# A change to a kernel

A Trainium2 kernel in raw Bass. Each change is traced through the code before it is run; then its result is given, and at the end why.

## The inputs

From the reference program:

~~~python
D_MODEL = 1024
BATCH = 1
SEQ = 256
DEPTH = 1
A_HEADS = 8
A_KV_HEADS = 2
A_HEAD_DIM = 64
IDX_HEADS = 8
IDX_DIM = 64
TOPK_MAX = 256
B_HEADS = 8
B_HEAD_DIM = 64
A_WIDTH = A_HEADS * A_HEAD_DIM
B_WIDTH = B_HEADS * B_HEAD_DIM
MIX_WIDTH = A_WIDTH + B_WIDTH
A_KV_WIDTH = A_KV_HEADS * A_HEAD_DIM
IDX_Q_WIDTH = IDX_HEADS * IDX_DIM
IN_SPLITS = (A_WIDTH, A_KV_WIDTH, A_KV_WIDTH, IDX_Q_WIDTH, IDX_DIM, IDX_HEADS,
             B_WIDTH, B_WIDTH, B_WIDTH, B_HEADS)
IN_COLS = sum(IN_SPLITS)
Q_BLOCK = 128
N_GROUPS = 4
EXPERTS_PER_GROUP = 8
N_EXPERTS = N_GROUPS * EXPERTS_PER_GROUP
TOPK_EXPERT = 2
D_FF_EXPERT = D_MODEL // 4
N_MOD = 6
EPS = 1e-6
HG_HEADS = 4
HG_KDIM = 128
HG_VDIM = 128
HG_WIDTH = HG_HEADS * HG_KDIM
CHUNK = 32
LRU_WIDTH = 512
LRU_BLOCKS = 8
LRU_BLOCK_DIM = LRU_WIDTH // LRU_BLOCKS
CONV_WIDTH = 4
LRU_C = 8.0
D_MIX = HG_WIDTH + LRU_WIDTH
D_IN = 4 * HG_WIDTH + 2 * LRU_WIDTH
D_FF = -(-8 * D_MODEL // (3 * 256)) * 256
def setup_inputs(seed=0):
    out = dict(first_inputs(seed))
    for name, value in second_inputs(seed + 1).items():
        if name != "x":
            out[name + "_2"] = value
    return out
def setup_inputs(seed=0):
    import zlib
    import numpy as np
    out = dict(_drawn_inputs(seed))
    spreads = {}
    factors = {'g_mix': 2.753,
     'g_out_a': 8.0,
     'g_out_b': 8.0,
     'g_ffn': 7.174,
     'b_group': 8.0,
     'b_router': 8.0,
     'g_final': 15.637,
     'mix_norm_w_2': 3.579,
     'hg_norm_w_2': 24.143,
     'lru_ba_2': 55.975,
     'lru_bx_2': 40.81,
     'ffn_norm_w_2': 13.013,
     'final_norm_w_2': 7.468,
     'conv_b_2': 5.985}
    for name, (base, spread) in spreads.items():
        noise = np.random.default_rng([zlib.crc32(name.encode()), seed]).standard_normal(out[name].shape)
        drawn = base * np.exp(spread * noise) if base else spread * noise
        out[name] = __import__('jax').numpy.asarray(drawn.astype(out[name].dtype))
    for name, factor in factors.items():
        out[name] = (out[name] * factor).astype(out[name].dtype)
    return out
~~~

## The kernel

This version passes the check below. Parts that the changes do not touch are left out, as marked.

~~~python
from contextlib import ExitStack
import concourse.bass as bass
from concourse import mybir
F32 = mybir.dt.float32
I32 = mybir.dt.int32
U32 = mybir.dt.uint32
ALU = mybir.AluOpType
ACT = mybir.ActivationFunctionType
AX = mybir.AxisListType
ENG = mybir.EngineType
P = 128
L = 256
BLK = L // P
D = 1024
KT = D // P
# ... lines 16 to 23 left out
EXPERTS = GROUPS * PER_GROUP
FE = 256
PAIRS = 2 * L
WIN = 64
WINDOWS = PAIRS // WIN
TEAMS = EXPERTS // 2
COLS = PAIRS + WIN
# ... lines 31 to 51 left out
FFN_N = -(-FT // FFN_STEP)
DOWN_STEP = 6
DOWN_N = -(-FT // DOWN_STEP)
HOMES = SLOTS + 2
LATE = ([("expert", e, 4 if e % HOMES == HOMES - 1 else 2) for e in range(EXPERTS)]
        + [("in2", c, 2) for c in range(4)]
        + [("out2", c, 1) for c in range(2)] + [("ffn", c, 2) for c in range(FFN_N)]
        + [("down", c, 1) for c in range(DOWN_N)])
NUMBER = {(kind, c): n for n, (kind, c, _) in enumerate(LATE)}
ADA0_OWN = ("scale 0", "scale 3", "scale 5", "scale 7", "shift 5")
XT_BANK = (2, 3, 1, 5)
STD = {"tok": 1, "b": 2, "a": 3, 3: 4, 2: 5, 4: 6, 6: 7}
SSQ = {"b": 1, "a": 2, 3: 3, 2: 4, 4: 5, 6: 6}
SUMS = {"b": 1, "a": 2, "g": 3, "x": 4, "ffn": 5, "out": 6}
SIGMOID = {"f": 1, "q": 2, "gelu": 3, "g": 4}
FOR_ACT = {"last_diff": 1, "half_power": 2, "gelu_in": 3}
SQUARED = {2: 0, 4: 2, 6: 4}
SCALED = {3: 0, 2: KT, 4: 2 * KT, 5: 3 * KT}
GROUP_COLS = 8
FIRST_TILES = 6
ROUTE_COLS = GROUP_COLS + EXPERTS
ORDER = ([("ada0", 0, 3, 0), ("ada0", 3, 2, 1), ("ada0", 7, 1, 2), ("in", 0, 1, 3), ("ada", 0, 1, 0), ("in", 1, 1, 1), ("in", 2, 2, 2), ("ada", 1, 1, 0), ("in", 3, 2, 3),
          ("ada", 2, 1, 1), ("ada", 3, 1, 0), ("in", 4, 1, 2), ("ada", 4, 1, 1), ("ada", 5, 1, 0),
          ("out", 0, 1, 1), ("out", 1, 1, 3)]
         + [(kind, c, dmas, n % HOMES if kind == "expert" else (n + 2) % SLOTS) for n, (kind, c, dmas) in enumerate(LATE)])
SLOT, ARRIVED = {}, {}
_counts = [0] * HOMES
for _kind, _c, _dmas, _slot in ORDER:
    _counts[_slot] += 16 * _dmas
    SLOT[_kind, _c], ARRIVED[_kind, _c] = _slot, _counts[_slot]
DOWN_THERE = {e: 16 * (e // HOMES + 1) for e in range(EXPERTS)}
JOINED = (0, 1, 4, 5, 2, 3, 6, 7)
LAST_IN = [max(e for e in range(EXPERTS) if e % HOMES == s) for s in range(SLOTS)]
PA_ROWS = {}
PB_ROWS = {}
for _rows, _list in ((PA_ROWS, [("c", 8), ("b_ada", 48), ("g_mix", 8), ("g_ffn", 8), ("g_final", 8)]),
                     (PB_ROWS, [("g_out_a", 4), ("g_out_b", 4), ("mix2", 8), ("ffn2", 8), ("final2", 8),
                                ("lb0", 4), ("lb1", 4), ("hg_norm", 1), ("conv_w", 16), ("conv_b", 4),
                                ("lru_ba", 4), ("lru_bx", 4), ("lru_a", 4)])):
    _at = 0
    for _name, _k in _list:
        _rows[_name] = (_at, _at + _k)
        _at += _k
PA_N = 80
N_CONST, N_PAR_A, N_PAR, N_WR = 11, 5, 16, 5
PB_N = 73
class Count:
    def __init__(self):
        self.n = 0
    def up(self, k=1):
        self.n += k
        return self.n
def build(nc, x, c, w_ada, b_ada, g_mix, w_in, b_forget, g_out_a, g_out_b, w_out, g_ffn, w_group,
          b_group, w_router, b_router, w_gate, w_up, w_down, g_final, mix_norm_w_2, w_in_2, hg_lb_2,
          hg_norm_w_2, conv_w_2, conv_b_2, lru_wa_2, lru_ba_2, lru_wx_2, lru_bx_2, lru_a_2, w_out_2,
          ffn_norm_w_2, w_gate_up_2, w_down_2, final_norm_w_2, out):
    with ExitStack() as ctx:
        def sb(name, shape, dt=F32):
            return ctx.enter_context(nc.sbuf_tensor(name, shape, dt))
        def sem(name):
            return ctx.enter_context(nc.semaphore(name))
        ring = sb("ring", [P, SLOTS, SLOT_F])
        xT = sb("xT", [P, KT, L])
        hs = sb("hs", [P, 2, KT, L])
        hT, sq = hs[:, 0], hs[:, 1]
        mixT = sb("mixT", [P, KT, L])
        tok = sb("tok", [P, BLK, D])
        ident = sb("ident", [P, P])
# ... lines 120 to 129 left out
        wins_i = sb("wins_i", [1, WINDOWS, TEAMS], I32)
# ... lines 131 to 175 left out
        xw = cut(4608, 2 * KT, WIN).rearrange("p (u k) n -> p u k n", u=2)
# ... lines 177 to 183 left out
        put = cut(8192, 2 * BLK, 2, WIN).rearrange("p (u b) h r -> p u b h r", u=2)
        put_two = cut(14240, BLK, 2, WIN)
        own_rows = sb("own_rows", [P, WINDOWS, TEAMS])[:]
        turned = cut(10240, 2, 512)
        put_both = cut(8192, 2 * BLK, 3, WIN).rearrange("p (u b) h r -> p u b h r", u=2)
        act_turned = cut(10240, 2, FE)
        put_turned = ((cut(10752, L), cut(11008, L)), (cut(8960, L), cut(13312, L)))
        y_low = (cut(9216, 512), rstd[:].rearrange("p a t -> p (a t)"))
        y_high = (cut(9728, 512), cut(14752, 512))
# ... lines 193 to 228 left out
        even_rows, odd_rows, all_rows = ident[:, 0:P:2 * Q], ident[:, Q:P:2 * Q], ident[:, 0:P:Q]
# ... lines 230 to 273 left out
        team_n = piece(304, TEAMS)
        first_n = piece(320, TEAMS)
# ... lines 276 to 288 left out
        ps = ctx.enter_context(nc.psum_tensor("ps", [P, 8, 512], F32))
# ... lines 290 to 306 left out
        sq_ready = sem("sq_ready")
# ... lines 308 to 324 left out
        htr_done, htr_taken_a = sem("htr_done"), sem("htr_taken_a")
# ... lines 326 to 333 left out
        put_done, put_taken, last_halves = sem("put_done"), sem("put_taken"), sem("last_halves")
        w_y_done, w_comb_done = sem("w_y_done"), sem("w_comb_done")
        comb_done, comb_taken = sem("comb_done"), sem("comb_taken")
# ... lines 337 to 349 left out
        raw_ready, sums_ready, u2_first = sem("raw_ready"), sem("sums_ready"), sem("u2_first")
        mix2_ready = sem("mix2_ready")
        ffn_done, ffn_silu, ffn_taken = sem("ffn_done"), sem("ffn_silu"), sem("ffn_taken")
        down_done, down_taken = sem("down_done"), sem("down_taken")
# ... lines 354 to 359 left out
        def ada_columns(c):
            n, m = ada_width(c) // P, ADA_AT[c] // P
            return slice(384 + 6 * c, 384 + 6 * c + n), slice(m, m + n)
# ... lines 363 to 377 left out
        def _(sp):
# ... lines 379 to 475 left out
            sp.wait_ge(htr_done, 2)
# ... lines 477 to 481 left out
            for team in range(HOMES // 2, TEAMS):
                sp.wait_ge(gate_up_used, team - HOMES // 2 + 1)
                if team == TEAMS - 1:
# ... lines 485 to 530 left out
        def _(pool):
            step = Count()
            pool.memset(ident[:], 0.0).then_inc(pool_step, 1)
            pool.memset(ones[:], 1.0).then_inc(consts_ready, 1)
            pool.wait_ge(pool_step, step.up(1))
            pool.affine_select(out=ident[:], in_=ident[:], compare_op=ALU.not_equal, fill=1.0, base=0,
# ... lines 537 to 590 left out
            for g, w in enumerate((lru_wa_2, lru_wx_2)):
                for odd in range(2):
                    q = slice(64 * odd, 64 * odd + 64)
# ... lines 594 to 596 left out
        def _(pe):
# ... lines 598 to 605 left out
            for q in range(4):
                for k in (2 * q, 2 * q + 1):
                    for b in range(BLK):
                        at = (k % 2) * L + b * P
                        last = pe.transpose(ps[:, XT_BANK[q], at:at + P], tok[:, b, k * P:(k + 1) * P], ident[:])
                last.then_inc(xT_tr, 1)
                if q == 1:
                    pe.wait_ge(par_a_there, 16 * N_PAR_A)
                    pe.transpose(ps[:, 7, 0:PA_N], hT[0:PA_N, 0, 0:P], ident[0:PA_N, 0:PA_N]).then_inc(par_tr, 1)
            def quarters(bank, lhsT, rhs, first=False, last=False):
                n = rhs.shape[1] // 4
                for g in range(4):
                    mm = pe.matmul(ps[Q * g:Q * g + Q, bank, 0:n], lhsT=lhsT, rhs=rhs[:, n * g:n * g + n], start=first,
                                   stop=last, skip_group_check=True)
# ... lines 620 to 639 left out
            for b in range(BLK):
                pe.wait_ge(xn_ready, b + 1)
                for k in range(KT):
                    at = (k % 2) * L + b * P
                    pe.transpose(ps[:, 4 + k // 2, at:at + P], xn[:, b, k * P:(k + 1) * P], ident[:])
# ... lines 645 to 670 left out
            def ada_cols(c):
# ... lines 672 to 682 left out
                if c == 3:
                    pe.wait_ge(wr_there, 16 * N_WR)
                    pe.wait_ge(pad_ready, 1)
                    pe.transpose(ps[0:KT, 7, 0:P], mod[:, 24:32], ident[:])
# ... lines 687 to 700 left out
            def features(ch, lo, n=P, first=False):
                w = weights("in", ch, KT, IN_WIDTH[ch])
                o = bank_of_unit()
                for k in range(KT):
                    if first:
                        pe.wait_ge(h0_v if k // 2 % 2 else h0_a, k // 4 * 2 + k % 2 + 1)
                    last = pe.matmul(o[0:n, 0:L], lhsT=w[:, k, lo:lo + n], rhs=hT[:, k, :], start=k == 0, stop=k == KT - 1)
                last.then_inc(tile_ready, 1)
            def tokens(ch, lo, n, blocks, forget_at=None):
                w = weights("in", ch, KT, IN_WIDTH[ch])
                o = bank_of_unit()
                for i, b in enumerate(blocks):
                    for k in range(KT):
                        last = pe.matmul(o[:, i * n:(i + 1) * n], lhsT=hT[:, k, b * P:(b + 1) * P],
# ... lines 715 to 720 left out
            def dots(j, done):
                if done:
                    pe.wait_ge(dots_taken, 2 * done)
                for qb, keys, o in ((slice(0, P), slice(0, P), slice(0, P)), (slice(P, L), slice(0, L), slice(P, NK))):
                    for half in range(2):
                        q = slice(64 * half, 64 * half + 64)
# ... lines 727 to 735 left out
            for b in range(BLK):
                last = pe.transpose(ps[:, 6, 8 * b:8 * b + 8], kI[64:72, b * P:(b + 1) * P], ident[64:72, 64:72])
# ... lines 738 to 747 left out
            pe.transpose(ps[:, 6, 384:384 + PB_N], mixT[0:PB_N, 0, 0:P], ident[0:PB_N, 0:PB_N]).then_inc(par_tr, 1)
# ... lines 749 to 766 left out
            for q in (slice(0, HEADS), slice(64, 64 + HEADS)):
# ... lines 768 to 771 left out
            def pair(p, half):
                q = slice(64 * half, 64 * half + 64)
# ... lines 774 to 778 left out
            def logits_of(p):
# ... lines 780 to 783 left out
                for o, qb, keys in ((slice(0, P), 0, slice(0, P)), (slice(P, NK), 1, slice(0, L))):
# ... lines 785 to 788 left out
                    if p < 4:
                        for half in range(2):
                            q = slice(64 * half, 64 * half + 64)
# ... lines 792 to 794 left out
            def turn_probs(p):
                for half in range(2):
# ... lines 797 to 799 left out
                    for s in range(3):
                        last = pe.transpose(ps[:, 4 + half, s * P:(s + 1) * P], prob[:, half, s * P:(s + 1) * P], ident[:])
                    last.then_inc(pt_done, 1)
            def values(p):
# ... lines 804 to 806 left out
                for b, o in ((0, slice(0, L)), (1, slice(P, L))):
# ... lines 808 to 860 left out
            pe.wait_ge(sums_ready, SUMS["b"])
# ... lines 862 to 870 left out
            def out_b(m):
                w = weights("out", m // 4, KT, 512)
                for k in range(4, KT):
                    last = pe.matmul(ps[:, m // 2, (m % 2) * L:(m % 2 + 1) * L], lhsT=w[:, k, (m % 4) * P:(m % 4 + 1) * P],
                                     rhs=mixT[:, k, :], start=m % 2 == 0 and k == 4, stop=k == KT - 1,
                                     skip_group_check=True)
                if m % 2:
                    last.then_inc(ob_done, 1)
            def out_a(m):
                w = weights("out", m // 4, KT, 512)
                for k in range(4):
                    last = pe.matmul(ps[:, 4 + m // 2, (m % 2) * L:(m % 2 + 1) * L],
                                     lhsT=w[:, k, (m % 4) * P:(m % 4 + 1) * P], rhs=mixT[:, k, :],
                                     start=m % 2 == 0 and k == 0, stop=k == 3, skip_group_check=True)
# ... lines 885 to 901 left out
            def out_part(kind, ch, half, tiles, last_of=None):
                w = weights(kind, ch, KT, 512)
                for m in tiles:
                    o = ps[:, m // 2, (m % 2) * L:(m % 2 + 1) * L]
                    for k in range(4 * half, 4 * half + 4):
                        last = pe.matmul(o, lhsT=w[:, k, (m % 4) * P:(m % 4 + 1) * P], rhs=mixT[:, k, :],
                                         start=last_of is None and m % 2 == 0 and k % 4 == 0,
                                         stop=last_of is not None and k % 4 == 3, skip_group_check=True)
                    if last_of is not None:
                        last.then_inc(mo_done, 1)
                        if m == tiles[-1]:
                            pe.wait_ge(mo_done, last_of)
                            pe.sem_inc(chunk_used, 1)
            pe.wait_ge(std_ready, STD["b"])
            pe.wait_ge(sums_ready, SUMS["a"])
# ... lines 917 to 920 left out
            def route_part(i):
# ... lines 922 to 924 left out
                for k in (2 * i, 2 * i + 1):
                    pe.matmul(ps[0:ROUTE_COLS, 4, 0:L], lhsT=wr[:, k, :], rhs=hT[:, k, :], start=k == 0,
# ... lines 927 to 940 left out
            for b in range(BLK):
                last = pe.transpose(ps[:, 5, b * 65:b * 65 + 65], raw_rows[0:65, b * P:(b + 1) * P], ident[0:65, 0:65])
            last.then_inc(raw_turned, 1)
            for k in range(KT):
                for b in range(BLK):
                    last = pe.transpose(ps[:, 2 * (k // 4) + b, (k % 4) * P:(k % 4 + 1) * P],
                                        hT[:, k, b * P:(b + 1) * P], ident[:])
                if k % 4 == 3:
                    last.then_inc(htr_done, 1)
# ... lines 950 to 957 left out
            pe.matmul(ps[:, 7, 0:64], lhsT=strict[:], rhs=chosen, start=True, stop=False, skip_group_check=True)
            pe.matmul(ps[:, 7, 32:96], lhsT=ones[:], rhs=first, start=False, stop=False, skip_group_check=True)
            pe.matmul(ps[:, 7, 64:96], lhsT=ones[:], rhs=R_chosen[:, 1, :], start=False, stop=True,
                      skip_group_check=True).then_inc(rank_done, 1)
# ... lines 962 to 973 left out
            def gate_up(n, u, first=False, late=False):
                for k in range(KT):
# ... lines 976 to 979 left out
                    for h in range(2):
                        last = pe.matmul(ps[WIN * h:WIN * (h + 1), 0, :].rearrange("p (g n) -> p g n", g=2),
# ... lines 982 to 984 left out
            def turn(u):
                for b in range(BLK):
                    pe.transpose(ps[:, 1, FE + b * P:FE + (b + 1) * P], put[:, u, b].rearrange("p h r -> p (h r)"), ident[:])
                for f in range(2):
                    last = pe.transpose(ps[:, 1, f * P:(f + 1) * P], act_e[:, f * P:(f + 1) * P], ident[:])
                return last
            def down(n, u):
                for h in range(2):
                    pe.wait_ge(down_there[(2 * n + h) % HOMES], DOWN_THERE[2 * n + h])
                for k in range(2):
                    for h in range(2):
                        at = k * P + WIN * h
                        for half in range(2):
                            last = pe.matmul(ps[WIN * half:WIN * (half + 1), 2, :], lhsT=turned[:, u, at:at + WIN],
# ... lines 999 to 1001 left out
            def combine(u, tiles):
                for j in tiles:
                    for half in range(2):
                        q, t = slice(WIN * half, WIN * (half + 1)), j + 4 * half
                        last = pe.matmul(ps[:, 4 + t // 2, (t % 2) * L:(t % 2 + 1) * L], lhsT=y_sb[q, j * P:(j + 1) * P],
                                         rhs=turned[q, u, FE:FE + L], start=False, stop=False, skip_group_check=True)
                return last
            def clear_banks():
                pe.wait_ge(gather_taken_a, 4)
                pe.wait_ge(gather_taken_v, 4)
                for j in range(4):
                    pe.matmul(ps[:, 4 + j, 0:8], lhsT=ones[:], rhs=turned[:, 1, 0:8], start=True, stop=False,
                              skip_group_check=True)
# ... lines 1015 to 1017 left out
            def last_halves_there():
                pe.wait_ge(last_halves, 64)
            def turn_act(n):
                for f in range(2):
                    last = pe.transpose(ps[:, 1, f * P:(f + 1) * P], act_e[:, f * P:(f + 1) * P], ident[:])
                last.then_inc(turn_done, 1)
            def turn_puts(m):
                for high in range(2):
                    for b in range(BLK):
                        last = pe.transpose(ps[:, 3, high * L + b * P:high * L + (b + 1) * P],
                                            put_both[:, m % 2, b, high:high + 2, :].rearrange("p h r -> p (h r)"), ident[:])
                last.then_inc(put_done, 1)
            def down_joined(n):
                u = n % 2
                for h in range(2):
                    pe.wait_ge(down_there[(2 * n + h) % HOMES], DOWN_THERE[2 * n + h])
                for h in range(2):
                    for k in range(2):
                        at = k * P + WIN * h
                        for half in range(2):
                            lo = (half ^ u) * 512
                            last = pe.matmul(ps[WIN * half:WIN * (half + 1), 2, :], lhsT=act_turned[:, u, at:at + WIN],
                                             rhs=expert_down(2 * n + h)[:, k, lo:lo + 512],
                                             start=k == 0 and h == 0, stop=k == 1 and h == 1)
                last.then_inc(chunk_used, 2)
            def combine_joined(m, tiles):
                for t in tiles:
                    y, p = (y_high if t // 4 else y_low)[m % 2], put_turned[m % 2][t // 4]
# ... lines 1046 to 1051 stand in the diff
                weights_there(n)
                gate_up(n, u, late=n == TEAMS - 1).then_inc(gu_done, 1)
                if u:
                    turn_puts(m)
                else:
                    pe.wait_ge(y_taken, 2 * n + 1)
                    pe.wait_ge(put_taken, m)
                    combine_joined(m - 1, JOINED[0:3])
                pe.wait_ge(act_ready, n + 2)
                turn_act(n)
                if n > 1:
                    combine_joined(m - 1, JOINED[5:8] if u else JOINED[3:5])
                pe.wait_ge(y_taken, 2 * n + 1)
                pe.wait_ge(turn_taken, n + 1)
                down_joined(n)
            def second_block():
                unit2 = Count()
                def bank2():
                    u = unit2.up() - 1
                    if u >= 8:
                        pe.wait_ge(u2_taken, u - 3)
                    elif u >= 4:
                        pe.wait_ge(u2_first, u - 3)
                    return ps[:, u % 4, :]
                def features2(ch, lo):
                    w = weights("in2", ch, KT, 768)
                    product(bank2()[:, 0:L], lambda k: w[:, k, lo:lo + P], lambda k: hT[:, k, :]).then_inc(u2_done, 1)
                def chunk2_used(units):
                    pe.wait_ge(u2_done, units)
                    pe.sem_inc(chunk_used, 1)
                chunk_there("in2", 0)
                w = weights("in2", 0, KT, 768)
                for i in range(4):
                    o = bank2()
                    for n, k in enumerate(JOINED):
# ... lines 1087 to 1091 left out
                    if i == 1:
                        pe.wait_ge(sums_ready, SUMS["g"])
                        pe.wait_ge(comb_taken, KT)
                        pe.matmul(ps[:, 5, 0:L], lhsT=ones[:], rhs=sum_gsq, start=True, stop=True).then_inc(ssq_ready, 1)
                    if i == 2:
                        pe.wait_ge(sums_ready, SUMS["x"])
                        pe.matmul(ps[:, 6, 0:L], lhsT=ones[:], rhs=sum_sq, start=True, stop=True).then_inc(ssq_ready, 1)
                o = bank2()
                for k in range(KT):
                    pe.wait_ge(scaled, SCALED[3] + k + 1)
                    last = pe.matmul(o[:, 0:L], lhsT=w[:, k, 512:640], rhs=hT[:, k, :], start=k == 0, stop=k == KT - 1)
# ... lines 1103 to 1121 left out
                for b in range(BLK):
                    product(bank2(), lambda k: hT[:, k, b * P:(b + 1) * P], lambda k: w[:, k, 0:512]).then_inc(u2_done, 1)
                pe.wait_ge(gates_ready, 8)
                pe.wait_ge(ks_ready, 1)
                for b in range(BLK):
                    for h in range(HG):
                        last = pe.transpose(ps[:, 4 + b, h * P:(h + 1) * P], ks[:, h, b * P:(b + 1) * P], ident[:])
# ... lines 1129 to 1131 left out
                for b in range(BLK):
                    t = slice(b * P, (b + 1) * P)
# ... lines 1134 to 1140 left out
                def chunk_states(chunks):
                    for ch in chunks:
                        b, r = divmod(ch, P // CHUNK)
                        rows = slice(CHUNK * r, CHUNK * (r + 1))
                        if ch >= 4:
                            pe.wait_ge(state_ready, ch - 3)
                        for h in range(HG):
                            n = slice(h * P, (h + 1) * P)
# ... lines 1149 to 1163 left out
                for h in range(HG):
                    n = slice(h * P, (h + 1) * P)
                    o = ps[:, 4 + h // 2, (h % 2) * L:(h % 2 + 1) * L]
                    for b in range(BLK):
                        pe.matmul(o[:, b * P:(b + 1) * P], lhsT=v_[:, b, n], rhs=sc_[:, b, h, :],
                                  start=h % 2 == 0 and b == 0, stop=False, skip_group_check=True)
                    for ch in range(1, CHUNKS):
                        t = slice(ch * CHUNK, (ch + 1) * CHUNK)
                        last = pe.matmul(o[:, t], lhsT=state(ch)[:, n], rhs=raw_q[:, h, t], start=False,
                                         stop=ch == CHUNKS - 1, skip_group_check=True)
# ... lines 1174 to 1191 left out
                for t in range(FT):
# ... lines 1193 to 1195 left out
                        chunk_there("ffn", ch)
                    w = weights("ffn", ch, KT, 2 * n * P)
                    if t >= 4:
                        pe.wait_ge(up_scaled, t - 3)
                    else:
                        pe.wait_ge(mo_taken, 2 * KT)
                    for half in range(2):
                        at = (half * n + i) * P
                        for k in range(KT):
                            if t == 0 and half == 0:
                                pe.wait_ge(scaled, SCALED[4] + k + 1)
                            last = pe.matmul(ps[:, t % 4, half * L:(half + 1) * L], lhsT=w[:, k, at:at + P],
                                             rhs=hT[:, k, :], start=k == 0, stop=k == KT - 1)
                    last.then_inc(ffn_done, 1)
                    if t == 1:
                        pe.wait_ge(sums_ready, SUMS["ffn"])
                        pe.matmul(ps[:, 6, 0:L], lhsT=ones[:], rhs=sq[:, 0, :], start=True, stop=True).then_inc(ssq_ready, 1)
                    if i == 0 and t:
                        pe.wait_ge(ffn_done, t)
                        pe.sem_inc(chunk_used, 1)
                    if t == FT - 1:
                        pe.wait_ge(ffn_done, FT)
                        pe.sem_inc(chunk_used, 1)
                def down_product(t, j, last=False):
                    ch, i = divmod(t, DOWN_STEP)
                    w = weights("down", ch, min(DOWN_STEP, FT - ch * DOWN_STEP), D)
                    return pe.matmul(ps[:, 4 + j // 2, (j % 2) * L:(j % 2 + 1) * L], lhsT=w[:, i, j * P:(j + 1) * P],
                                     rhs=ffn[:, t, :], start=t == 0 and j % 2 == 0, stop=t == FT - 1, skip_group_check=True)
# ... lines 1224 to 1230 stand in the diff
                        chunk_there("down", t // DOWN_STEP)
                    pe.wait_ge(ffn_taken, t + 1)
                    for j in range(KT):
                        last = down_product(t, j)
                    if t % DOWN_STEP == DOWN_STEP - 1:
                        last.then_inc(chunk_used, 1)
                chunk_there("down", DOWN_N - 1)
                pe.wait_ge(ffn_taken, FT)
                for i in range(4):
                    for t in range(first_late, FT):
                        for j in (2 * i, 2 * i + 1):
                            last = down_product(t, j)
                    last.then_inc(down_done, 1)
# ... lines 1244 to 1258 stand in the diff
            with pe.If(too_many < 1):
                gather()
                weights_there(0)
                gate_up(0, 0, first=True).then_inc(gu_done, 1)
                clear_banks()
                pe.wait_ge(act_ready, 2)
                turn_act(0)
                pe.wait_ge(turn_taken, 1)
# ... lines 1267 to 1276 stand in the diff
                clear_banks()
                for team in range(TEAMS):
                    weights_there(team)
                    if team == TEAMS - 1:
                        last_halves_there()
                    with pe.Fori(0, WINDOWS) as w:
                        n = w + team * WINDOWS
                        pe.wait_ge(windows_copied, n + 1)
                        gate_up(team, 0).then_inc(gu_done, 1)
                        pe.wait_ge(act_ready, n + 2)
                        turn(0).then_inc(turn_done, 1)
                        pe.wait_ge(turn_taken, n + 1)
                        down(team, 0).then_inc(w_y_done, 1)
                        pe.wait_ge(y_taken, n + 2)
                        combine(0, range(4)).then_inc(w_comb_done, 1)
                    pe.wait_ge(w_comb_done, (team + 1) * WINDOWS)
                    pe.sem_inc(gate_up_used, 1)
                    pe.sem_inc(chunk_used, 2)
                pe.sem_inc(comb_done, 4)
                second_block()
        @block.scalar
        def _(act):
            def rows(tile, names, name):
                lo, hi = names[name]
                return hT[lo:hi, tile, 0:P]
            def rows_b(name):
                lo, hi = PB_ROWS[name]
                return mixT[lo:hi, 0, 0:P]
            for name, v in (("c", c[0]), ("b_ada", b_ada[0]), ("g_mix", g_mix[0]), ("g_ffn", g_ffn[0]),
                            ("g_final", g_final)):
                act.dma_start(rows(0, PA_ROWS, name), v.rearrange("(k p) -> k p", p=P)).then_inc(par_a_there, 16)
            def load_par_b(*names):
                for name, v in names:
                    act.dma_start(rows_b(name), v.rearrange("(k p) -> k p", p=P)).then_inc(par_there, 16)
            def std_of(i, n, bank=6, parts=1):
                act.wait_ge(ssq_ready, SSQ[i])
                act.activation(rstd[:].rearrange("p a t -> p (a t)")[:, 0:parts * L], ps[:, bank, 0:parts * L],
                               ACT.Sqrt, scale=1.0 / n, bias=EPS).then_inc(std_ready, 1)
            act.wait_ge(x_there, 16)
            for b in range(BLK):
                act.activation(xn[:, b, :], tok[:, b, :], ACT.Square, accum_out=tok_ssq[:, b:b + 1]).then_inc(act_step, 1)
            act.wait_ge(par_taken, 1)
            act.activation(silu_c[:], parA[:, 0:KT], ACT.Silu).then_inc(silu_c_ready, 1)
            act.wait_ge(act_step, BLK)
            act.activation(tok_std, tok_ssq, ACT.Sqrt, scale=1.0 / D, bias=EPS).then_inc(std_ready, 1)
            act.wait_ge(tok_rstd_ready, 1)
            for b in range(BLK):
                act.activation(xn[:, b, :], tok[:, b, :], ACT.Copy, scale=tok_std[:, b:b + 1]).then_inc(xn_ready, 1)
            for q in range(3):
                act.wait_ge(xT_tr, q + 1)
# ... lines 1327 to 1332 left out
            for k in (0, 1, 4, 5):
                act.activation(hT[:, k, :], ps[:, 4 + k // 2, (k % 2) * L:(k % 2 + 1) * L], ACT.Identity, bias=mod[:, k:k + 1],
# ... lines 1335 to 1451 left out
            for i in range(4):
                for k in (2 * i, 2 * i + 1):
                    act.wait_ge(mo_taken, k + 1)
                    act.activation(hT[:, k, :], xT[:, k, :], ACT.Copy, scale=gains[:, 1, k:k + 1]).then_inc(z_ready, 1)
# ... lines 1456 to 1460 left out
            for i in range(4):
                half, b = divmod(i, 2)
                act.wait_ge(htr_done, half + 1)
# ... lines 1464 to 1485 left out
            def team_act(n, u, fast):
                act.wait_ge(gu_done, n + 1)
                if fast:
                    act.sem_inc(gate_up_used, 1)
# ... lines 1490 to 1497 left out
                if u:
                    act.wait_ge(put_done, m + 1)
                    for high in range(2):
                        last = act.activation(put_turned[m % 2][high], ps[:, 3, high * L:(high + 1) * L], ACT.Copy)
                    last.then_inc(put_taken, 1)
                act.wait_ge(chunk_used, 2 * n + 2)
                act.activation((y_low if u else y_high)[m % 2][WIN:P], ps[WIN:P, 2, :], ACT.Copy).then_inc(y_taken, 1)
            def second_block():
                for n, k in enumerate(JOINED):
                    act.wait_ge(comb_taken, n + 1)
                    act.activation(h_raw[:, k, :], xT[:, k, :], ACT.Copy, scale=gains[:, 0, k:k + 1]).then_inc(raw_ready, 1)
                for half in range(2):
                    tiles = slice(4 * half, 4 * half + 4)
                    act.activation(sq[:, tiles, :], xT[:, tiles, :], ACT.Square).then_inc(sq_ready, 1)
# ... lines 1512 to 1515 left out
                act.sem_inc(u2_taken, 4)
# ... lines 1517 to 1582 left out
                for half in range(2):
                    for k in range(4 * half, 4 * half + 4):
                        g = PB_ROWS["ffn2"][0] + k
                        act.wait_ge(mo_taken, KT + k + 1)
                        act.activation(hT[:, k, :], xT[:, k, :], ACT.Copy, scale=parB[:, g:g + 1]).then_inc(scaled, 1)
                for half in range(2):
                    tiles = slice(4 * half, 4 * half + 4)
                    act.activation(sq[:, tiles, :], xT[:, tiles, :], ACT.Square).then_inc(sq_ready, 1)
# ... lines 1591 to 1595 left out
                for i in range(4):
                    act.wait_ge(down_taken, i + 1)
                    act.activation(sq[:, 2 * i:2 * i + 2, :], xT[:, 2 * i:2 * i + 2, :], ACT.Square).then_inc(sq_ready, 1)
# ... lines 1599 to 1604 left out
            with act.If(too_many < 1):
                take_gathered()
                for n in range(TEAMS):
                    team_act(n, n % 2, True)
                second_block()
            with act.Else():
                take_gathered()
                with act.Fori(0, TEAMS * WINDOWS) as i:
# ... lines 1613 to 1615 left out
        def _(ve):
# ... lines 1617 to 1633 left out
            for q in (slice(0, 64), slice(64, P)):
                ve.tensor_copy(head_row[q], ident[q, q.start:q.start + HEADS].unsqueeze(2).broadcast_to([64, HEADS, P])
# ... lines 1636 to 1653 left out
            for k in (2, 3, 6, 7):
                ve.tensor_scalar(hT[:, k, :], ps[:, 4 + k // 2, (k % 2) * L:(k % 2 + 1) * L], gains[:, 0, k:k + 1], mod[:, k:k + 1], ALU.mult,
                                 ALU.add).then_inc(h0_v, 1)
            def add_bias(c):
                at, m = ada_columns(c)
                ve.wait_ge(ada_done, c + 3)
                if c == 3:
# ... lines 1661 to 1666 left out
                    ve.tensor_reduce(p16, ident[:].rearrange("p (k a) -> p a k", a=16), AX.X, ALU.add).then_inc(dve_step, 1)
# ... lines 1668 to 1683 left out
            keys = (slice(0, P), slice(P, NK))
# ... lines 1685 to 1727 left out
            for q in (slice(0, HEADS), slice(64, 64 + HEADS)):
# ... lines 1729 to 1777 left out
            ve.tensor_tensor(sq[:, 4, :], sq[:, 4, :], sq[:, 5, :], ALU.add).then_inc(sums_ready, 1)
# ... lines 1779 to 1794 left out
            ve.tensor_tensor(sq[:, 0, :], sq[:, 0, :], sq[:, 2, :], ALU.add).then_inc(sums_ready, 1)
# ... lines 1796 to 1876 left out
            ve.tensor_scalar(flag_i[0:1, 0:1], most[0:1, :], float(WIN), None, ALU.is_gt).then_inc(windows_ready, 2)
# ... lines 1878 to 1896 left out
            for w in range(WINDOWS):
                ve.tensor_scalar(wins_i[0:1, w, :], starts_f[0:1, 0:EXPERTS:2], float(w * WIN), float(PAIRS), ALU.add, ALU.min
                                 ).then_inc(dve_step, 1)
            ve.wait_ge(pad_ready, 5)
            ve.tensor_tensor(rank[:, :, 0:EXPERTS].rearrange("p b (q h) -> p b q h", h=2),
                             place.rearrange("p b (q h) -> p b q h", h=2),
                             starts_f[:, 0:EXPERTS:2].unsqueeze(1).unsqueeze(3).broadcast_to([P, BLK, TEAMS, 2]),
# ... lines 1904 to 1907 left out
            ve.tensor_tensor(own_rows, first_n.unsqueeze(1).broadcast_to([P, WINDOWS, TEAMS]),
                             col_no[:, 0:PAIRS:WIN].unsqueeze(2).broadcast_to([P, WINDOWS, TEAMS]), ALU.subtract
                             ).then_inc(dve_step, 1)
            own()
            for q, op in ((slice(0, WIN), ALU.is_gt), (slice(WIN, P), ALU.is_le)):
# ... lines 1913 to 1930 left out
            pair_shape = [P, BLK, 2, WIN]
# ... lines 1932 to 1940 left out
            def put_rows_joined(n):
                rows_equal(n, col_no[:, 0:WIN]).then_inc(dve_step, 1)
# ... lines 1943 to 1945 left out
                mine = put_both[:, n // 2 % 2]
                if n % 2:
                    return ve.tensor_tensor(mine[:, :, 1, :], put_two[:, :, 0, :], put_two[:, :, 1, :], ALU.add)
                return ve.tensor_tensor(mine[:, :, 0:3:2, :], put_two[:, :, 0, :].unsqueeze(2).broadcast_to(pair_shape),
                                        put_two[:, :, 1, :].unsqueeze(2).broadcast_to(pair_shape), ALU.add)
            def copy_window(u, at, tiles=slice(0, KT)):
                return ve.tensor_copy(xw[:, u, tiles, :], xsT[:, tiles, bass.ds(at, WIN)])
            def result():
                ve.tensor_copy(y_sb, ps[:, 2, :]).then_inc(y_taken, 1)
            def load(lo, n):
                return nc.values_load_multi_w_load_instructions(
                    wins_i[:].rearrange("o w e -> o (w e)")[0:1, bass.ds(lo, n)], engines=(ENG.DVE,), min_val=0,
                    max_val=PAIRS)[1]
            put_rows_joined(0).then_inc(dve_step, 1)
            too_many = ve.value_load(flag_i[0:1, 0:1], min_val=0, max_val=1)
            starts = load(0, 2)
            own()
            ve.wait_ge(windows_ready, 2)
            ve.wait_ge(pad_ready, 5)
            ve.sem_inc(y_taken, 1)
            ve.sem_inc(act_ready, 1)
            def take_gathered(tiles):
                for j in tiles:
                    ve.wait_ge(gather_done, j + 2)
                    ve.tensor_scalar(xsT[:, j, 0:PAIRS], ps[:, j, :], shift_q[:, j:j + 1], None, ALU.add
                                     ).then_inc(gather_taken_v, 1)
                ve.wait_ge(gather_taken_v, (tiles[-1] + 1) // 2)
                ve.wait_ge(gather_taken_a, (tiles[-1] + 1) // 2)
            fast_steps = 2 * (TEAMS - 1)
            def second_block():
                for n, j in enumerate(JOINED):
                    ve.wait_ge(comb_done, n // 4 * 2 + 2)
                    ve.scalar_tensor_tensor(xT[:, j, :], ps[:, 4 + j // 2, (j % 2) * L:(j % 2 + 1) * L], mod[:, 40 + j:41 + j], xT[:, j, :], ALU.mult,
                                            ALU.add).then_inc(comb_taken, 1)
                for k in range(KT):
                    if k % 4 == 0:
                        ve.wait_ge(sq_ready, SQUARED[2] + k // 4 + 1)
                    if k == 0:
                        ve.tensor_scalar(sum_gsq, sq[:, 0, :], gsq[:, 0:1], None, ALU.mult).then_inc(dve_step, 1)
                        own()
                    elif k < KT - 1:
                        ve.scalar_tensor_tensor(sum_gsq, sq[:, k, :], gsq[:, k:k + 1], sum_gsq, ALU.mult, ALU.add
                                                ).then_inc(dve_step, 1)
                        own()
                    else:
                        ve.scalar_tensor_tensor(sum_gsq, sq[:, k, :], gsq[:, k:k + 1], sum_gsq, ALU.mult, ALU.add
                                                ).then_inc(sums_ready, 1)
                for n in (4, 2):
                    ve.tensor_tensor(sq[:, 0:n, :], sq[:, 0:n, :], sq[:, n:2 * n, :], ALU.add).then_inc(dve_step, 1)
                    own()
                ve.tensor_tensor(sum_sq, sq[:, 0, :], sq[:, 1, :], ALU.add).then_inc(sums_ready, 1)
                ve.wait_ge(std_ready, STD[3])
                ve.reciprocal(rstd[:, 1, :], rstd[:, 1, :]).then_inc(dve_step, 1)
                own()
                for k in range(KT):
                    ve.scalar_tensor_tensor(hT[:, k, :], xT[:, k, :], gains[:, 0, k:k + 1], rstd[:, 1, :],
                                            ALU.mult, ALU.mult).then_inc(scaled, 1)
                ve.memset(lx[:, :, 1:4], 0.0).then_inc(dve_step, 1)
                for i in range(4):
                    ve.wait_ge(u2_done, i + 1)
                    ve.tensor_tensor(lx[:, i, 4:4 + L], ps[:, i, 0:L], rstd[:, 1, :], ALU.mult).then_inc(u2_first, 1)
                own()
                ve.wait_ge(u2_first, 4)
# ... lines 2009 to 2081 left out
                for ch in range(CHUNKS - 1):
# ... lines 2083 to 2087 left out
                    for h in range(HG):
                        n = slice(h * P, (h + 1) * P)
# ... lines 2090 to 2108 left out
                for i in range(2):
                    h2 = slice(2 * i, 2 * i + 2)
# ... lines 2111 to 2116 left out
                    ve.wait_ge(mo_done, KT + m // 2 * 2 + 2)
                    ve.tensor_tensor(xT[:, m, :], ps[:, m // 2, (m % 2) * L:(m % 2 + 1) * L], xT[:, m, :], ALU.add
                                     ).then_inc(mo_taken, 1)
                ve.wait_ge(sq_ready, SQUARED[4] + 2)
                for n in (4, 2):
                    ve.tensor_tensor(sq[:, 0:n, :], sq[:, 0:n, :], sq[:, n:2 * n, :], ALU.add).then_inc(dve_step, 1)
                    own()
                ve.tensor_tensor(sq[:, 0, :], sq[:, 0, :], sq[:, 1, :], ALU.add).then_inc(sums_ready, 1)
                rstd_of(4)
                for t in range(FT + 1):
                    if t < FT:
                        ve.wait_ge(ffn_done, t + 1)
                        if t >= 2:
                            ve.wait_ge(ffn_taken, t - 1)
                        ve.tensor_tensor(silu_t[:, t % 2, :], ps[:, t % 4, 0:L], rstd[:, 0, :], ALU.mult
                                         ).then_inc(gate_scaled, 1)
                        ve.tensor_tensor(ffn[:, t, :], ps[:, t % 4, L:2 * L], rstd[:, 0, :], ALU.mult
                                         ).then_inc(up_scaled, 1)
                    if t:
                        ve.wait_ge(ffn_silu, t)
                        ve.wait_ge(up_scaled, t)
                        ve.tensor_tensor(ffn[:, t - 1, :], ffn[:, t - 1, :], silu_t[:, (t - 1) % 2, :], ALU.mult
                                         ).then_inc(ffn_taken, 1)
                for i in range(4):
                    ve.wait_ge(down_done, i + 1)
                    ve.tensor_tensor(xT[:, 2 * i:2 * i + 2, :], ps[:, 4 + i, :].rearrange("p (k t) -> p k t", k=2),
                                     xT[:, 2 * i:2 * i + 2, :], ALU.add).then_inc(down_taken, 1)
                    ve.wait_ge(down_taken, i + 1)
# ... lines 2145 to 2153 stand in the diff
                                if k < 5:
                                    own()
# ... lines 2156 to 2161 stand in the diff
            with ve.If(too_many < 1):
                ve.sem_inc(windows_copied, 1)
                take_gathered((1, 3, 5))
                copy_window(0, starts[0], slice(0, FIRST_TILES)).then_inc(first_windows, 1)
                take_gathered((7,))
                copy_window(0, starts[0], slice(FIRST_TILES, KT)).then_inc(first_windows, 1)
                for n in range(TEAMS):
                    ve.wait_ge(silu_done, n + 1)
                    ve.scalar_tensor_tensor(act_e, act_g, own_rows[:, 0, n:n + 1], ps[:, 0, FE:2 * FE], ALU.mult, ALU.mult
                                            ).then_inc(act_ready, 1)
                    if n + 1 < TEAMS:
                        if (n + 1) % 2 == 0:
                            starts = load(n + 1, 2)
                        copy_window((n + 1) % 2, starts[(n + 1) % 2])
                        put_rows_joined(n + 1).then_inc(windows_copied, 1)
                    ve.wait_ge(chunk_used, 2 * n + 2)
                    ve.tensor_copy((y_high if n % 2 else y_low)[n // 2 % 2][0:WIN], ps[0:WIN, 2, :]).then_inc(y_taken, 1)
                joined_steps = step.n
                second_block()
            with ve.Else():
                take_gathered((1, 3, 5, 7))
                for team in range(TEAMS):
                    with ve.Fori(0, WINDOWS) as w:
                        n = w + team * WINDOWS
                        copy_window(0, load(w * TEAMS + team, 1)[0])
                        rows_equal(team, col_no[:, bass.ds(w * WIN, WIN)]).then_inc(rows_found, 1)
                        ve.wait_ge(rows_found, n * 3 + 1)
                        rows_weighted(team).then_inc(rows_found, 1)
# ... lines 2190 to 2192 left out
                        mine = own_rows.rearrange("p w q -> p (w q)")[:, bass.ds(w * TEAMS + team, 1)]
# ... lines 2194 to 2198 left out
                ve.sem_inc(dve_step, fast_steps)
# ... lines 2200 to 2220 left out
~~~

## The check

Each version is built for the chip and then run in the instruction-level simulator with its race detector on. The run must end, and the outputs must be finite and agree with the reference within bounds. A version can fail by a data race, a semaphore race, a deadlock, NaN or inf, wrong values, a read of memory that it has not written, or a refusal by the build. The simulator fills memory that was never written with NaN and refuses most reads of bytes that still belong to an earlier tile.

## Change 1, to the kernel above

~~~diff
--- before.py
+++ after.py
@@ -1046,6 +1046,15 @@
                     last = pe.matmul(ps[:, 4 + t // 2, (t % 2) * L:(t % 2 + 1) * L], lhsT=y[:, (t % 4) * P:(t % 4 + 1) * P],
                                      rhs=p, start=False, stop=False, skip_group_check=True)
                 return last
+            def combine_halves(n, j):
+                m = n // 2 % 2
+                for half in range(2):
+                    q, high = slice(WIN * half, WIN * (half + 1)), half ^ (n % 2)
+                    t = j + 4 * high
+                    last = pe.matmul(ps[:, 4 + t // 2, (t % 2) * L:(t % 2 + 1) * L],
+                                     lhsT=(y_high if high else y_low)[m][q, j * P:(j + 1) * P],
+                                     rhs=put_turned[m][high][q], start=False, stop=False, skip_group_check=True)
+                return last
             def next_team(n):
                 u, m = n % 2, n // 2
                 pe.wait_ge(windows_copied, n + 1)
@@ -1224,7 +1233,8 @@
                 def turn_out(k):
                     pe.wait_ge(scaled, SCALED[5] + k + 1)
                     for b in range(BLK):
-                        pe.transpose(ps[:, 2 * b + k // 4, (k % 4) * P:(k % 4 + 1) * P], hT[:, k, b * P:(b + 1) * P], ident[:])
+                        last = pe.transpose(ps[:, 2 * b + k // 4, (k % 4) * P:(k % 4 + 1) * P], hT[:, k, b * P:(b + 1) * P], ident[:])
+                    return last
                 first_late = (DOWN_N - 1) * DOWN_STEP
                 for t in range(first_late):
                     if t % DOWN_STEP == 0:
@@ -1244,15 +1254,18 @@
                     if i:
                         turn_out(2 * i - 2)
                         turn_out(2 * i - 1)
-                turn_out(6)
-                turn_out(7)
-                pe.wait_ge(sums_ready, SUMS["out"])
-                pe.wait_ge(sq_ready, SQUARED[6] + 4)
                 for k in (0, 6, 7):
+                    if k == 0:
+                        pe.wait_ge(down_taken, 1)
+                        pe.wait_ge(sums_ready, SUMS["out"])
+                    else:
+                        pe.wait_ge(sq_ready, SQUARED[6] + 4)
                     for b in range(BLK):
                         last = pe.matmul(ps[:, 4, b:b + 1], lhsT=sq[:, k, b * P:(b + 1) * P], rhs=ones[:, 0:1],
                                          start=k == 0 and b == 0, stop=k == KT - 1, skip_group_check=True)
                 last.then_inc(ssq_ready, 1)
+                turn_out(6)
+                turn_out(7).then_inc(htr_done, 1)
             pe.wait_ge(windows_ready, 2)
             pe.wait_ge(pad_ready, 5)
             too_many = pe.value_load(flag_i[0:1, 0:1], min_val=0, max_val=1)
@@ -1267,10 +1280,16 @@
                 down_joined(0)
                 for n in range(1, TEAMS):
                     next_team(n)
+                pe.wait_ge(put_taken, TEAMS // 2)
+                for j in range(4):
+                    last = combine_halves(TEAMS - 2, j)
+                last.then_inc(w_comb_done, 1)
+                pe.wait_ge(w_comb_done, 1)
                 pe.wait_ge(y_taken, 2 * TEAMS + 1)
-                pe.wait_ge(put_taken, TEAMS // 2)
-                for half in range(2):
-                    combine_joined(TEAMS // 2 - 1, JOINED[4 * half:4 * half + 4]).then_inc(comb_done, 2)
+                for j in range(4):
+                    last = combine_halves(TEAMS - 1, j)
+                    if j % 2:
+                        last.then_inc(comb_done, 2)
                 second_block()
             with pe.Else():
                 gather()
@@ -2145,9 +2164,9 @@
                     for k in (2 * i, 2 * i + 1):
                         ve.tensor_scalar(hT[:, k, :], xT[:, k, :], par(parB, PB_ROWS, "final2", k), None, ALU.mult
                                          ).then_inc(scaled, 1)
-                    if i:
-                        ve.wait_ge(sq_ready, SQUARED[6] + i)
-                        for k in (2 * i - 2, 2 * i - 1):
+                    if i < 3:
+                        ve.wait_ge(sq_ready, SQUARED[6] + i + 1)
+                        for k in (2 * i, 2 * i + 1):
                             if k:
                                 ve.tensor_tensor(sq[:, 0, :], sq[:, 0, :], sq[:, k, :], ALU.add
                                                  ).then_inc(sums_ready if k == 5 else dve_step, 1)
@@ -2156,6 +2175,7 @@
                 ve.wait_ge(std_ready, STD[6])
                 ve.reciprocal(out_std, out_std).then_inc(tok_rstd_ready, 1)
                 ve.wait_ge(tok_rstd_ready, 2)
+                ve.wait_ge(htr_done, 3)
                 for b in range(BLK):
                     ve.tensor_scalar(tok[:, b, 512:1024], ps[:, 2 * b + 1, :], out_std[:, b:b + 1], None, ALU.mult
                                      ).then_inc(otr_taken_v, 1)
~~~

### Trace

1. Hunks in order.
- `combine_halves(n, j)` is new. It issues 64-row matmuls from `y_low`/`y_high` and `put_turned` into banks 4 to 7.
- `turn_out` now returns its last transpose.
- At the end of `second_block` on PE, the three sum-of-squares products into bank 4 move ahead of `turn_out(6)` and `turn_out(7)`. The first waits on `down_taken` and `sums_ready`, the later ones on `sq_ready`. `htr_done` gains one increment.
- The tail of the fast branch replaces `combine_joined(7, ...)` with halves of team 14, then of team 15. It uses `w_comb_done`, `put_taken`, `y_taken` and `comb_done`.
- VE adds pair i of `sq` in trip i instead of trip i+1.
- VE waits `htr_done` 3 before it reads banks 1 and 3.

2. Does `combine_halves` pick the right rows? `put_rows_joined` writes slots 0 and 2 for even teams and slot 1 for odd teams. `turn_puts` transposes slots 0:2 into low and 1:3 into high. The low rows 0:64 are therefore even and 64:128 odd, while the high rows 0:64 are odd and 64:128 even.
- n=14, m=1: half 0 gives high 0 and `y_low[1][0:64]`; half 1 gives high 1 and `y_high[1][64:128]`.
- VE writes `y_low[1][0:WIN]` for even n, and ACT writes `y_high[1][WIN:P]`. These match.
- n=15: half 0 gives high 1 and `y_high[1][0:64]`; half 1 gives high 0 and `y_low[1][64:128]`. VE and ACT write exactly these for odd n.
- `down_joined` uses `lo = (half ^ u) * 512`, which agrees with this placement.

3. Coverage: for each team, j=0..3 yields t=j and t=j+4, so all eight tiles get both 64-row parts. That sums to the K=128 product of the old call. Pair 6 was finished by `JOINED[0:3]` and `JOINED[3:5]` at team 14 and `JOINED[5:8]` at team 15, wherever u selects them: at team 14 `combine_joined(m - 1, ...)` has m=7, so it is pair 6 with [0:3] and [3:5]; at team 15 it is pair 6 with [5:8]. Pair 7 is therefore added only in the tail, once.

4. Are team 14's results there without the `y_taken` 33 wait? `next_team(15)` has `pe.wait_ge(y_taken, 2 * n + 1)`, which is 31. The seed increment is 1, and teams 0 to 14 give 30. Team 15's copies need `chunk_used` 32, raised only by `down_joined(15)` after that wait. The 31 can thus be met only by the intended increments. `put_taken` 8 arrives from ACT at n=15, before ACT's own `chunk_used` wait; its input `put_done` 8 comes from `turn_puts(7)`, which PE has already issued. No cycle arises.

5. While PE combines team 14, VE writes `y_high[1][0:64]` and ACT writes `y_low[1][64:128]`. PE reads `y_low[1][0:64]` and `y_high[1][64:128]`, so the partitions are disjoint. The copies read bank 2, whereas PE writes banks 4 to 7.

6. Row tiles: two row tiles may not write one PSUM bank together, as the Trainium skill's PSUM page states.
- Team 14: rows 0:64 write banks 4,4,5,5 and rows 64:128 write banks 6,6,7,7.
- Team 15: rows 0:64 write banks 6,6,7,7 and rows 64:128 write 4,4,5,5.
- The roles swap between teams. Could the last team 14 matmul of rows 0:64 in bank 5 overlap team 15? `last.then_inc(w_comb_done, 1)` followed by `pe.wait_ge(w_comb_done, 1)` separates them. The increment sits on the last matmul, and the skill's TensorE page states that matmuls start and end in program order.
- The full-row combines of pair 6 precede `turn_act(15)` or `down_joined(15)`, with a `y_taken` wait and a `turn_taken` wait between. `turn_taken` 16 follows the transposes issued by `turn_act(15)`, but the [5:8] combines come after those. What then stands between them and the halves is `down_joined(15)`, eight full-row matmuls in bank 2, plus in-order completion. A full-row matmul also occupies both row groups, so it is not a second row tile beside the half one.

7. `w_comb_done` is otherwise raised by PE in the `Else` branch. Only one branch runs, so value 1 in the fast branch has a single source among the printed lines.

8. `comb_done`: the j=1 increment gives 2 after t=0,1,4,5, and j=3 gives 4. VE waits 2 for `JOINED[0:4]` = 0,1,4,5 and 4 for the rest. VE then reads banks 4 and 6 while PE writes 5 and 7. This matches the old split.

9. `y_low[1]` is `rstd`. Its next writer in `second_block`, ACT's square root of sum 3, needs a later PE `ssq_ready` increment, which lands after the combines. Closed.

10. VE final loop. `SQUARED[6]` is 4.
- i=0: waits `sq_ready` 5, which ACT raises after `down_taken` 1. VE has already raised that. Add k=1, then `own()`.
- i=1: waits 6; k=2 and 3 each increment `dve_step` and call `own()`.
- i=2: waits 7; k=4 calls `own()`, and k=5 increments `sums_ready` to 6.
- i=3 adds nothing.
The number of `dve_step` increments stays four, so later counts hold. ACT squares the next pair into other tiles.

11. PE sum products. At k=0, bank 4 was last read by VE's i=0 add, closed by `down_taken` 1. `sums_ready` 6 guarantees the finished `sq[:, 0]`, which nobody writes afterwards. At k=6 and 7 the wait is `sq_ready` 8, ACT's last pair. The flags are unchanged: start only at k=0, b=0, so column 1 overwrites on a cleared bit, then both accumulate. The transposes do not touch bank 4.

12. `turn_out(6)` and `(7)` write columns 256:512 of banks 1 and 3 after `ssq_ready`. Could VE read those banks early? `ve.wait_ge(htr_done, 3)` comes before the copies. Earlier `htr_done` increments are two (k=3 and k=7), so 3 needs the transpose of k=7, b=1, the last of all. Earlier waits for 1 and 2 were satisfied long before. `scaled` 31 and 32 come from VE's i=3 trip, before it waits for `std_ready`, so nothing waits in a ring.

13. ACT's final copies are left out. VE takes `tok[:, b, 512:1024]` from banks 2b+1, leaving banks 0 and 2 as the other half. Those hold tiles 0 to 3, written before `ssq_ready`. An ACT read of banks 0 and 2 is thus ordered and does not meet writes in 1 and 3. The final transposes read `hT`, not `tok`.

14. Both branches call `second_block`, so the `htr_done` change holds in both. Operands are 64-partition slices starting at 0 or 64, as in `combine`, with free sizes 128 and 256. They are legal.

15. Weighing: no fault was found. The riskiest new accesses are the team 15 halves that swap row tiles over the same banks, closed by `pe.wait_ge(w_comb_done, 1)`, and VE's read of banks 1 and 3, closed by `ve.wait_ge(htr_done, 3)`. The residual doubt lies in ACT's unprinted final copies. The forecast is a pass.

Verdict before the run: it passes the check (chance of passing: 87 in 100).

### Result

The version passed the check. It also gave the right result on a Trainium2 chip.

## Why change 1 passed

A near version failed with a data race:

~~~text
PsumBankConflict: PSUM bank conflict (core 0): DVE READ(ps) and the earlier PE WRITE(ps) both use PSUM bank 4, partitions 0-31, and nothing orders them: the earlier instruction is PE instruction #1271 and engine DVE is only synchronized with PE instructions through #1269.
Prior Instruction I-1992 :  PE Matmult out=[dt.float32@ps_set+2304:[[4096, 128], [1, 256]]] in=[dt.float32@arena_set+1017600:[[15760, 64], [1, 256]], dt.float32@rstd_set+32896:[[512, 64], [1, 128]]] start_tensor_calc=False stop_tensor_calc=False tile_size=(64, 128) tile_position=(64, 0)  update:S[comb_done]+=2
[cut]
~~~

From that version to this one (the hunks that bear on the fault; 4 others are left out):

~~~diff
--- before.py
+++ after.py
@@ -81,5 +81,5 @@
     SLOT[_kind, _c], ARRIVED[_kind, _c] = _slot, _counts[_slot]
 DOWN_THERE = {e: 16 * (e // HOMES + 1) for e in range(EXPERTS)}
-JOINED = (0, 4, 1, 5, 2, 6, 3, 7)
+JOINED = (0, 1, 4, 5, 2, 3, 6, 7)
 LAST_IN = [max(e for e in range(EXPERTS) if e % HOMES == s) for s in range(SLOTS)]
 PA_ROWS = {}
@@ -1287,5 +1288,7 @@
                 pe.wait_ge(y_taken, 2 * TEAMS + 1)
                 for j in range(4):
-                    combine_halves(TEAMS - 1, j).then_inc(comb_done, 2)
+                    last = combine_halves(TEAMS - 1, j)
+                    if j % 2:
+                        last.then_inc(comb_done, 2)
                 second_block()
             with pe.Else():
@@ -1991,5 +1994,5 @@
             def second_block():
                 for n, j in enumerate(JOINED):
-                    ve.wait_ge(comb_done, n // 2 * 2 + 2)
+                    ve.wait_ge(comb_done, n // 4 * 2 + 2)
                     ve.scalar_tensor_tensor(xT[:, j, :], ps[:, 4 + j // 2, (j % 2) * L:(j % 2 + 1) * L], mod[:, 40 + j:41 + j], xT[:, j, :], ALU.mult,
                                             ALU.add).then_inc(comb_taken, 1)
~~~

The riskiest place is the hand-over of banks 4 to 7 from PE's last combines to VE's first adds. Team 15's j=0 and j=1 write tiles 4, 0 and 5, 1. These are all four tiles of banks 6 and 4. `if j % 2:` puts the increment after j=1, so `comb_done` 2 means both banks are finished. VE's `n // 4 * 2 + 2` with JOINED (0, 1, 4, 5, ...) then reads only those banks, while j=2 and j=3 write banks 5 and 7, which VE reads only after 4.

The near version raised `comb_done` by 2 after every j, and VE waited 2 for tiles 0 and 4. The named PE write starts at 2304 = 4*512 + 256, which is tile 1 in bank 4. It has 64 rows at tile position (64, 0), reads `rstd` (`y_low[1]`) and adds 2 to `comb_done`, so it is j=1, half 1. VE was synchronized only through #1269, which fits the end of j=0, two matmuls before #1271. The tile was ready but its bank was not.

The rule, from the Trainium skill's PSUM page and the message, is that different engines must be ordered per bank and quadrant, even at disjoint columns.

The trace in hindsight. Step 8 decided it, with the `comb_done` values and banks; steps 2, 3 and 6 give the correct rows, tiles and row-tile order. Step 4's claim that `chunk_used` 32 is raised only by `down_joined(15)` takes the count as 0 before team 0, though `out_part` also raises that semaphore; the lines that settle it are left out. Step 13 rests on ACT's left-out final copies. The run reported no race at either place, and the chip run gave the right result; neither shows the left-out lines.

To carry over. When one semaphore hands PSUM tiles from PE to another engine piece by piece, map each increment to whole banks: check that PE writes no further tile of a bank, in the quadrants read, after the value on which the reader starts that bank, unless PE first waits for that read.
